# A change to a kernel

A Trainium2 kernel in raw Bass. Each change is traced through the code before it is run; then its result is given, and at the end why.

## The inputs

From the reference program:

~~~python
D_MODEL = 1024
BATCH = 1
SEQ = 256
DEPTH = 1
CHUNK = 64
MEM_LEN = 256
FOX_HEADS = 8
FOX_HEAD_DIM = 64
FOX_WIDTH = FOX_HEADS * FOX_HEAD_DIM
POOL_WIDTH = D_MODEL - FOX_WIDTH
POOL_WINDOWS = (2, 4, 8, 16)
POOL_GROUPS = len(POOL_WINDOWS)
POOL_GROUP_DIM = POOL_WIDTH // POOL_GROUPS
IN_COLS = 3 * FOX_WIDTH + POOL_WIDTH + FOX_HEADS
MEM_HEADS = 4
MEM_HEAD_DIM = 128
MEM_WIDTH = MEM_HEADS * MEM_HEAD_DIM
D_FF = ((-(-8 * D_MODEL // 3) + 255) // 256) * 256
Q_BLOCK = 128
EPS = 1e-6
DEPTH_2 = 2
N_A_LAYERS = DEPTH_2 // 2
N_B_LAYERS = DEPTH_2 - N_A_LAYERS
HEAD_DIM = 64
N_HEADS = D_MODEL // (2 * HEAD_DIM)
D_FF_2 = 2816
CONV_WIDTH = 3
NORM_EPS = 1e-6
_drawn_inputs = setup_inputs
def setup_inputs(seed=0):
    out = dict(first_inputs(seed))
    for name, value in second_inputs(seed + 1).items():
        if name != "x":
            out[name + "_2"] = value
    return out
def setup_inputs(seed=0):
    import zlib
    import numpy as np
    out = dict(_drawn_inputs(seed))
    spreads = {}
    factors = {'g_q_fox': 3.135,
     'g_k_fox': 3.151,
     'g_mem_q': 6.713,
     'g_mem_kv': 4.337,
     'g_q_mem': 6.553,
     'g_k_mem': 6.325,
     'g_ffn': 5.26,
     'kv_norm_g_2': 28.392,
     'attn_subln_g_2': 39.512,
     'norm_g_2': 6.601,
     'attn_lambda_2': 8.0}
    for name, (base, spread) in spreads.items():
        noise = np.random.default_rng([zlib.crc32(name.encode()), seed]).standard_normal(out[name].shape)
        drawn = base * np.exp(spread * noise) if base else spread * noise
        out[name] = __import__('jax').numpy.asarray(drawn.astype(out[name].dtype))
    for name, factor in factors.items():
        out[name] = (out[name] * factor).astype(out[name].dtype)
    return out
~~~

## The kernel

This version passes the check below. Parts that the changes do not touch are left out, as marked.

~~~python
import math
from contextlib import ExitStack
import numpy as np
import concourse.bass as bass
from concourse import mybir
F32 = mybir.dt.float32
F32R = mybir.dt.float32r
ALU = mybir.AluOpType
ACT = mybir.ActivationFunctionType
AX = mybir.AxisListType
P = 128
S = 256
TOKS = S // P
D = 1024
KD = D // P
HALF = 512
# ... lines 17 to 24 left out
RING = 3
UNIT = 2048
U_IN, U_MK, U_OUT, U_MV0, U_MQ, U_MV1, U_MO = 0, 8, 10, 14, 15, 17, 18
# ... lines 28 to 60 left out
def build(nc, a, out):
# ... lines 62 to 65 left out
    with ctx:
        def sb(name, shape, dt=F32):
            return ctx.enter_context(nc.sbuf_tensor(name, shape, dt))
        def sem(name):
            return ctx.enter_context(nc.semaphore(name))
        raw = [sb(f"w_raw{s}", [P, UNIT]) for s in range(RING)]
# ... lines 72 to 77 left out
        Z = sb("Z", [P, TOKS, 4 * HALF])
# ... lines 79 to 91 left out
        work = sb("work", [P, 4096])
        junk = sb("junk", [P, HALF])
        tmp = sb("tmp", [P, TOKS, HALF])
# ... lines 95 to 129 left out
        scores = [work[:, 384 * i:384 * i + 384] for i in range(4)]
        probs = [work[:, 1536 + 384 * i:1920 + 384 * i] for i in range(4)]
        pT = [work[:, 3072 + 512 * i:3584 + 512 * i] for i in range(2)]
        gate = work[:, 0:512].rearrange("p (t c) -> p t c", t=2)
        actn = work[:, 512:1024].rearrange("p (t c) -> p t c", t=2)
        uT = work[:, 1024:1024 + 4 * (S + 2)].rearrange("p (k t) -> p k t", k=4)
        convx = QT
        qz_g = [QT[:, :, :].rearrange("p (c m) t -> p m c t", m=2),
                Z[:, :, 0:D].rearrange("p m (c t) -> p m c t", c=4)]
        mprobs = [work[:, 512 * i:512 * i + 512] for i in range(4)]
        PAD = 8
        pool_rows = Z[:, :, 0:2 * (PAD + S)].rearrange("p t (g c) -> p t g c", g=2)
        poolT = [pool_rows[:, g // 2, g % 2, :] for g in range(4)]
        kt_hi = KT[:, 4:8, :].rearrange("p c t -> p (c t)")
        win = [kt_hi[:, (PAD + S) * i:(PAD + S) * (i + 1)] for i in range(2)]
        win16 = [Z[:, i, 2 * (PAD + S):3 * (PAD + S)] for i in range(2)]
        wmean = kt_hi[:, 2 * (PAD + S):2 * (PAD + S) + S]
        mixT = gpost[:, :].rearrange("p (g t) -> p g t", g=4)
        osq = Z[:, :, 2 * HALF:3 * HALF]
        conv_places = [Z[:, :, 0:512], Z[:, :, 512:1024], Z[:, :, 1024:1536], Z[:, :, 1536:2048],
                       nat[:, :, 0:512], nat[:, :, 512:1024]]
        k_nat = [Z[:, :, 0:512], Z[:, :, 512:1024]]
        q_nat = [Z[:, :, 1024:1536], Z[:, :, 1536:2048]]
        B = [ctx.enter_context(nc.psum_tensor(f"B{i}", [P, HALF], F32)) for i in range(6)]
        T = [ctx.enter_context(nc.psum_tensor(f"T{i}", [P, HALF], F32)) for i in range(2)]
        PAIR = [(B[0], B[1]), (B[2], B[3]), (B[4], B[5])]
        TURN = [T[0], T[1], B[4], B[5]]
        TURN_LATE = [T[0], T[1], B[2], B[3]]
        TURN_MEM = [T[1], B[5], B[4], B[2]]
        def turn_banks(name):
            return {"ffn0": TURN_MEM, "ffn4": TURN_LATE}.get(name, TURN)
        GU = PAIR[2]
        FILL = PAIR[1]
        OUTP = (PAIR[0], PAIR[1])
        MQB, MVB = PAIR[0], PAIR[1]
        MO0, MO1 = (B[2], B[3]), (B[0], B[1])
        MOP = ((MO0[0], MO1[0]), (MO0[1], MO1[1]))
        F0 = (B[3], B[0])
        AO = (PAIR[0], PAIR[2])
# ... lines 169 to 174 stand in the diff
        in_id, in_small, in_const = sem("ident_in"), sem("small_in"), sem("const_in")
        in_gain, in_xgain = sem("gain_rows_in"), sem("mix_gain_row_in")
        gain_T, gain_ok = sem("gains_turned"), sem("gains_ready")
        post_in = sem("post_gain_in")
        mem_t, mem_hi, mem_lo = sem("mem_chunks_turned"), sem("mem_T_hi_written"), sem("mem_T_lo_written")
        mo_t, mo_hi, mo_lo = sem("mem_out_turned"), sem("mem_out_T_hi_written"), sem("mem_out_T_lo_written")
        mix_t, mix_hi, mix_lo = sem("fox_out_turned"), sem("fox_T_hi_written"), sem("fox_T_lo_written")
        pool_hi, pool_lo = sem("pool_T_hi_written"), sem("pool_T_lo_written")
        fill_tok0 = sem("fill_group_tok0_done")
        mv_tok0 = sem("memory_values_tile0_done")
        t_done, xt_hi, xt_lo = sem("chunk_turned"), sem("xt_hi_written"), sem("xt_lo_written")
        ssq, rstd = sem("row_squares_summed"), sem("row_rstd_ready")
        h_up = sem("h_part_updated")
        tok0_done = sem("sum_tok0_half_done")
        mq_tok0 = sem("memory_queries_tok0_done")
        ev_a, ev_d = sem("group_evacuated_tok0"), sem("group_evacuated_tok1")
        hn_sq, hn_sum, hn_r, hn_x = sem("head_squared"), sem("head_summed"), sem("head_rstd"), sem("head_normed")
        ht, ht_a, ht_d = sem("heads_turned"), sem("heads_T_bank0_out"), sem("heads_T_bank1_out")
        wf_hi_s, wf_lo_s = sem("wf_hi_written"), sem("wf_lo_written")
        f_done, f_raw, f_out = sem("f_product"), sem("f_product_out"), sem("f_logit_out")
        f_act, f_log = sem("f_exp_ln"), sem("f_log_ready")
        c_done, c_out, c_hi = sem("cumsum_done"), sem("cumsum_out"), sem("cumsum_hi_written")
        logf_0, sel_ok = sem("log_f_zeroed"), sem("selectors_ready")
        pt_done, pt_out = sem("pool_turned"), sem("pool_T_out")
        mixed_ok, py_done = sem("pool_mixed"), sem("pool_product")
        mixed16_ok, pads16_ok = sem("widest_window_mixed"), sem("widest_window_pads_zero")
        at_s, at_x, at_e, at_r, at_c, at_v = (sem("scores_done"), sem("row_max_ready"),
                                                    sem("exp_done"), sem("probs_turned"), sem("probs_T_out"),
                                                    sem("values_done"))
        at_o, at_a = sem("attention_out"), sem("diff_probs_ready")
        pads_ok = sem("pool_pads_zero")
        eps_l = sem("eps_sum2_ready")
        kv_t, kv_hi, kv_lo = sem("kv_chunks_turned"), sem("kv_T_hi_written"), sem("kv_T_lo_written")
        q_t, q_hi, q_lo = sem("q_chunks_turned"), sem("q_T_hi_written"), sem("q_T_lo_written")
        ao_t, ao_hi, ao_lo = sem("head_pair_turned"), sem("head_pair_T_hi_written"), sem("head_pair_T_lo_written")
        qz_ok = sem("query_halves_zeroed")
# ... lines 211 to 222 left out
        EV_IN, EV_MEMKV, EV_CIN, EV_K, EV_Q0, EV_V0, EV_Q1, EV_V1 = 0, 4, 6, 12, 14, 15, 16, 17
        EV_P = EV_IN + 3
        SLOTS = ((2, 3), (3, 2), (1, 1), (2, 1), (1, 1), (2, 1), (1, 1), (1, 3))
        HN_D = 5
        FILL_Q, FILL_V = ((3, 3), (3, 4)), ((2, 3), (3, 3), (2, 1), (2, 0))
        @block.sync
        def _(sp):
            def load(u, slot, parts):
                if not (isinstance(u, int) and u < RING):
                    sp.wait_ge(*((w0_lo, 4 * u - 8) if isinstance(u, int) and u < RING + 2 else (w_lo, u - RING - 1)))
                for dst, src in parts:
                    sp.dma_start(dst, src).then_inc(w_loaded[slot], 16)
            def k_unit(u, w, k0, col):
                v = w.rearrange("(k p) f -> p k f", p=P)
                r = raw[u % RING][:, :].rearrange("p (k c) -> p k c", k=4)
                load(u, u % RING, [(r[:, i:i + 2, :], v[:, k0 + i:k0 + i + 2, col:col + HALF]) for i in (0, 2)])
            def ffn(u0, w_gu, w_dn):
                gu = w_gu.rearrange("(k p) f -> p k f", p=P)
                def up(j, u, slot, k0):
                    r = raw[slot][:, :].rearrange("p (k c) -> p k c", k=4)
                    load(u, slot, [(r[:, :, 0:256], gu[:, k0:k0 + 4, bass.ds(j * 256, 256)]),
                                   (r[:, :, 256:512], gu[:, k0:k0 + 4, bass.ds(j * 256 + FF, 256)])])
                def down(j, u, slot):
                    rows = w_dn[bass.ds(j * 256, 256), :].rearrange("(k p) f -> p k f", p=P)
                    load(u, slot, [(raw[slot][:, D * k:D * k + D], rows[:, k, :]) for k in range(2)])
                up(0, u0, u0 % RING, 0)
                up(0, u0 + 1, (u0 + 1) % RING, 4)
                def step(i):
                    up(i + 1, u0 + 2 + 3 * i, (u0 + 2) % RING, 0)
                    up(i + 1, u0 + 3 + 3 * i, (u0 + 3) % RING, 4)
                    down(i, u0 + 4 + 3 * i, (u0 + 4) % RING)
                with sp.Fori(0, FJ - 2) as i:
                    step(i)
                step(FJ - 2)
                down(FJ - 1, u0 + 32, (u0 + 32) % RING)
            def k_groups(u0, w, cols):
                for g, col in enumerate(cols):
# ... lines 260 to 270 stand in the diff
            k_groups(U_MK, a["w_mem_kv"][0], (0,))
            for n, (k0, col) in enumerate(((4, 0), (4, 512), (0, 0), (0, 512))):
                k_unit(U_OUT + n, a["w_out"][0], k0, col)
            k_unit(U_MV0, a["w_mem_kv"][0], 0, 512)
            k_groups(U_MQ, a["w_mem_q"][0], (0,))
            k_unit(U_MV1, a["w_mem_kv"][0], 4, 512)
            k_unit(U_MO, a["w_mem_out"][0], 0, 0)
            k_unit(U_MO + 1, a["w_mem_out"][0], 0, 512)
            ffn(U_FFN[0], a["w_gate_up"][0], a["w_down"][0])
            ffn(U_FFN[1], a["ffn_w_gu_2"][0, 0], a["ffn_w_down_2"][0, 0])
            k_groups(U_CIN, a["conv_w_in_2"][0], (0, 1024, 2048, 1536, 2560, 512))
            k_groups(U_COUT, a["conv_w_out_2"][0], (0, 512))
            ffn(U_FFN[2], a["ffn_w_gu_2"][0, 1], a["ffn_w_down_2"][0, 1])
            ffn(U_FFN[3], a["ffn_w_gu_2"][1, 0], a["ffn_w_down_2"][1, 0])
            k_groups(U_K, a["w_kv_2"], (0, 512))
            k_groups(U_Q0, a["attn_w_q_2"][0], (0,))
            k_groups(U_V0, a["w_kv_2"], (1024,))
            k_groups(U_Q1, a["attn_w_q_2"][0], (512,))
            k_groups(U_V1, a["w_kv_2"], (1536,))
            for n, (k0, col) in enumerate(((0, 0), (0, 512), (4, 0), (4, 512))):
                k_unit(U_O + n, a["attn_w_o_2"][0], k0, col)
            ffn(U_FFN[4], a["ffn_w_gu_2"][1, 1], a["ffn_w_down_2"][1, 1])
            for t in range(TOKS):
                for half in range(2):
                    sp.wait_ge(h_up, h_ready("out", t, half))
                    sp.dma_start(out[0, t * P:t * P + P, half * HALF:half * HALF + HALF],
                                 h[:, t, half * HALF:half * HALF + HALF]).then_inc(out_done, 16)
            sp.wait_ge(out_done, 64)
        @block.gpsimd
        def _(pool):
            steps = [0]
            def link(ins):
                steps[0] += 1
                ins.then_inc(pool_step, 1)
                pool.wait_ge(pool_step, steps[0])
            for o, n in ((G_MEMKV, "g_mem_kv"), (G_MEMQ, "g_mem_q"), (G_FFN, "g_ffn")):
                pool.dma_start(grow2[o - G_ROWS1:o - G_ROWS1 + 8, :],
# ... lines 308 to 323 left out
            with nc.allow_non_contiguous_dma(reason="8 columns of w_in"):
                pool.dma_start(wf[:, :, :], a["w_in"][0].rearrange("(k p) f -> p k f", p=P)[:, :, 2048:2056])\
# ... lines 326 to 429 left out
        def _(act):
            act.dma_start(ident[:, :], a["c_ident"]).then_inc(in_id, 16)
            act.dma_start(grow2[0:8, :], a["g_mix"][0].rearrange("(k c) -> k c", c=P)).then_inc(in_xgain, 16)
            def split(u, slot, n, to=None):
# ... lines 434 to 438 left out
                act.activation(whi[slot if to is None else to][:, :], raw[slot][:, :], ACT.Copy).then_inc(w_hi, 1)
# ... lines 440 to 443 left out
            def turned_hi(name, gain_cols, t, k0=0, k1=KD):
                for k in range(k0, min(k1, CHUNKS[name])):
# ... lines 446 to 448 left out
                    act.activation(xhi[:, k, t * P:t * P + P], turn_banks(name)[k // 2][:, (k % 2) * P:(k % 2) * P + P], ACT.Copy,
                                   scale=gains[:, g:g + 1]).then_inc(xt_hi, 1)
            def tok_squares(stat, src, t, waits):
                for half in range(2):
# ... lines 453 to 456 left out
                    act.activation(junk[:, :], src(t, half), ACT.Square, scale=math.sqrt(MEAN[stat] / D),
                                   accum_out=SS[:, ST[stat], t, half:half + 1]).then_inc(ssq, 1)
            def h_squares(stat, reader, t):
                waits = [(in_x[t], 16)] * 2 if reader == "x" else [(h_up, h_ready(reader, t, half)) for half in range(2)]
                tok_squares(stat, lambda t, half: h[:, t, half * HALF:half * HALF + HALF], t, waits)
# ... lines 462 to 474 left out
            def evac(e, u_last, dst, pair, stat):
                act.wait_ge(w_used, u_last + 1)
                act.wait_ge(rstd, 2 * ST[stat] + 1)
                act.activation(dst, pair[0][:, :], ACT.Copy, scale=RS[:, ST[stat], 0:1]).then_inc(ev_a, 1)
# ... lines 479 to 484 left out
            def heads_out(n, dst, gain_col=None, scale=1.0, bank=T[0]):
                act.wait_ge(ht, 2 * n + 1)
                g = scale if gain_col is None else gains[:, gain_col:gain_col + 1]
                act.activation(dst, bank[:, :].rearrange("p (c t) -> p c t", c=2), ACT.Copy, scale=g)\
                    .then_inc(ht_a, 1)
            def mem_round_hi(r):
                t, k0 = r // 2, 4 * (r % 2)
                act.wait_ge(mem_t, r + 1)
                for j in range(4):
                    g = G_MEMKV + k0 + j
                    act.activation(yhi[:, k0 + j, t * P:t * P + P], T[1][:, j * P:j * P + P], ACT.Copy,
                                   scale=gains[:, g:g + 1]).then_inc(mem_hi, 1)
            def mem_squares(t):
                tok_squares("mem", lambda t, half: nat[:, t, half * HALF:half * HALF + HALF], t, [(in_mem[t], 16)] * 2)
            def fill_evac(g, dst, stat):
                act.wait_ge(fill_tok0, g + 1)
                act.wait_ge(rstd, 2 * ST[stat] + 1)
                act.activation(dst, FILL[0][:, :], ACT.Copy, scale=RS[:, ST[stat], 0:1]).then_inc(ev_a, 1)
            def fox_queries_out():
                act.wait_ge(ht, 2 * HT_QF + 1)
                act.wait_ge(qz_ok, 2)
                for m in range(2):
                    r = slice(m * FOX_DH, m * FOX_DH + FOX_DH)
                    ins = act.activation(qz_g[0][r, m, 0:2, :], T[0][r, :].rearrange("p (c t) -> p c t", c=2), ACT.Copy,
                                         scale=gains[r, G_QF:G_QF + 1])
                ins.then_inc(ht_a, 1)
            def probs_out(r0, i, cols, bank=None):
                act.wait_ge(at_r, r0 + i + 1)
                if i >= 2:
                    act.wait_ge(at_v, r0 + i - 1)
                src = T[i % 2] if bank is None else bank
                act.activation(pT[i % 2][:, 0:cols], src[:, 0:cols], ACT.Copy).then_inc(at_c, 1)
            def causal_exp(x0, i, src, sign=1.0):
                act.wait_ge(at_x, x0 + 2 * i + 2)
                for t, c0, c1 in ((0, 0, 128), (1, 128, 384)):
                    col = 2 * i + t
                    act.activation(probs[i % 4][:, c0:c1], src[:, c0:c1], ACT.Exp,
                                   bias=nmax[:, col:col + 1], scale=sign, accum_out=lsum[:, col:col + 1]).then_inc(at_e, 1)
            def fox_exp(i):
# ... lines 524 to 529 stand in the diff
                    turned_hi("x", lambda k: G_MIX + k, 0, k, k + 2)
                    act.wait_ge(in_w0[k // 2], 16)
                c = slice(k % 4 * HALF, k % 4 * HALF + HALF)
                act.activation(whi[k // 4][:, c], raw[k // 4][:, c], ACT.Copy).then_inc(w0_hi, 1)
            h_squares("h0", "x", 0)
            turned_hi("x", lambda k: G_MIX + k, 1)
            split_at(2)
            h_squares("h0", "x", 1)
            for t in range(TOKS):
                act.dma_start(nat[:, t, :], a["mem"][0, t * P:t * P + P, :]).then_inc(in_mem[t], 16)
            act.wait_ge(in_small, 64)
            act.activation(wfhi[:, :, :], wf[:, :, :], ACT.Copy).then_inc(wf_hi_s, 1)
            split_at(3)
            evac(EV_IN, 1, Z[:, 0, 0:512], PAIR[0], "h0")
            act.wait_ge(sel_ok, 2)
            head_square(0, Z[:, :, 0:512], EV_IN)
            act.wait_ge(f_done, 1)
            act.activation(fT[:, :], T[0][0:FOX_H, 0:S], ACT.Copy).then_inc(f_raw, 1)
            split_at(4, 5)
            act.wait_ge(f_out, 3)
            act.activation(fl[:, 2, :], fl[:, 1, :], ACT.Exp, scale=-1.0).then_inc(f_act, 1)
            act.wait_ge(lam_ok, 2)
            act.activation(lam4[:, 2:4], lam4[:, 0:2], ACT.Exp).then_inc(lam_ok, 1)
            act.wait_ge(f_act, 1)
            act.activation(fl[:, 3, :], fl[:, 2, :], ACT.Ln, bias=1.0).then_inc(f_act, 1)
            evac(EV_IN + 1, 3, Z[:, 0, 512:1024], PAIR[1], "h0")
            act.wait_ge(gain_ok, 6)
            fox_queries_out()
            head_square(1, Z[:, :, 512:1024], EV_IN + 1)
            split_at(6)
            mem_round_hi(0)
            split_at(7)
            act.wait_ge(c_done, 1)
            act.activation(cT[0:CK, :], B[3][0:CK, 0:S], ACT.Copy).then_inc(c_hi, 1)
            evac(EV_IN + 2, 5, Z[:, 0, 1536:2048], PAIR[2], "h0")
            heads_out(HT_KF, KT[:, 0:2, :], G_KF)
            split_at(8)
            fox_exp(0)
            for i in range(FOX_H):
# ... lines 569 to 578 left out
                elif i == 2:
                    act.wait_ge(pt_done, 1)
                    act.activation(pool_rows[:, 0, :, PAD:PAD + S], T[1][:, :].rearrange("p (c t) -> p c t", c=2), ACT.Copy)\
# ... lines 582 to 588 left out
                elif i == 6:
                    act.wait_ge(py_done, 1)
                    act.wait_ge(w_used, U_IN + 8)
                    for g in range(4):
                        act.activation(xhi[:, 4 + g, :], B[g // 2][:, g % 2 * S:g % 2 * S + S], ACT.Copy,
                                       scale=gains[:, G_POOL + g:G_POOL + g + 1]).then_inc(pool_hi, 1)
            fill_evac(1, nat[:, 0, HALF:D], "mem")
            split_at(12)
            head_square(2, nat[:, :, HALF:D], EV_MEMKV)
            for t in range(TOKS):
                act.wait_ge(mix_t, t + 1)
                act.activation(xhi[:, 0:4, t * P:t * P + P], T[t][:, :].rearrange("p (k c) -> p k c", k=4), ACT.Copy)\
# ... lines 601 to 603 left out
            heads_out(HT_KM, memKT[:, 0:2, :], G_KM, bank=B[4])
            split_at(15)
            def query_squares(t):
# ... lines 607 to 609 left out
                act.activation(SQ[:, t * HALF:t * HALF + HALF], MQB[t][:, :], ACT.Square,
                               scale=RS[:, ST["h1"], t:t + 1]).then_inc(hn_sq, 1)
            def mem_exp(t, g):
                act.wait_ge(at_x, M_X + 2 * t + g + 1)
                for i in (2 * g, 2 * g + 1):
                    col = MEM_H * t + i
                    act.activation(mprobs[i][:, t * S:t * S + S], B[4 + g][:, i % 2 * S:i % 2 * S + S], ACT.Exp,
                                   bias=nmax[:, col:col + 1], accum_out=lsum[:, col:col + 1]).then_inc(at_e, 1)
            def mem_probs_out(t):
                if t:
                    act.wait_ge(at_v, FOX_H + 2)
                for g in range(2):
                    act.wait_ge(at_r, M_R + 2 * t + g + 1)
                    act.activation(pT[g][:, :], T[g][:, :], ACT.Copy).then_inc(at_c, 1)
            def mem_out_hi(t):
                act.wait_ge(mo_t, t + 1)
                act.activation(xhi[:, 0:4, t * P:t * P + P], T[1 - t][:, :].rearrange("p (k c) -> p k c", k=4), ACT.Copy)\
# ... lines 627 to 635 left out
            act.activation(QT[:, 0:4, 0:P], T[0][:, :].rearrange("p (c t) -> p c t", c=4), ACT.Copy,
# ... lines 637 to 644 left out
            act.activation(memV[:, 0, :], MVB[0][:, :], ACT.Copy, scale=RS[:, ST["mem"], 0:1]).then_inc(ev_a, 1)
# ... lines 646 to 658 left out
            def kv_round_hi(r):
                t, k0 = r // 2, 4 * (r % 2)
                act.wait_ge(kv_t, r + 1)
                for j in range(4):
                    g = G_KV + k0 + j
                    ins = act.activation(yhi[:, k0 + j, t * P:t * P + P], T[1][:, j * P:j * P + P], ACT.Copy,
                                         scale=gains[:, g:g + 1])
                ins.then_inc(kv_hi, 1)
            def ffn(f, stat, reader, gain, k0=0, kv=False):
# ... lines 668 to 678 left out
                def act_out(j, hi=ahi[:, :]):
                    act.wait_ge(act_t, FJ * f + j + 1)
                    act.activation(hi, T[0][:, :], ACT.Copy).then_inc(act_hi, 1)
# ... lines 682 to 712 left out
            def conv_u_out(p):
# ... lines 714 to 719 left out
                act.activation(uT[:, 2 * p % 4:2 * p % 4 + 2, 2:2 + S], u, ACT.Copy)
                for k in (2 * p, 2 * p + 1):
                    ins = act.activation(convx[:, k, :], u[:, k % 2, :], ACT.Copy,
                                         scale=gains[:, G_CONV + 16 + k:G_CONV + 17 + k])
                ins.then_inc(conv_u, 1)
            def conv_hi(p):
                act.wait_ge(conv_x, p + 1)
                act.wait_ge(w_used, U_CIN + 11 if p < 2 else U_CIN + 12)
                act.activation(xhi[:, 2 * p:2 * p + 2, :], convx[:, 2 * p:2 * p + 2, :], ACT.Copy).then_inc(xt_hi, 2)
# ... lines 729 to 753 left out
            def q_round_hi(j):
                act.wait_ge(q_t, j + 1)
                for c in range(2):
                    g = n2(1, 2) + 2 * j + c
                    ins = act.activation(xhi[:, 2 * j + c, :], T[j % 2][:, c * S:c * S + S], ACT.Copy,
                                         scale=gains[:, g:g + 1])
                ins.then_inc(q_hi, 1)
            def queries_out(g, bank):
                act.wait_ge(ht, 2 * (HT_QD + g) + 1)
                act.wait_ge(qz_ok, 2 * g + 4)
                for m in range(2):
                    r = slice(m * DIFF_DH, m * DIFF_DH + DIFF_DH)
                    for c in range(2):
                        ins = act.activation(qz_g[g][r, m, c, :], bank[r, c * S:c * S + S], ACT.Copy,
# ... lines 768 to 780 left out
            heads_out(HT_KD, KT[:, 0:2, :], bank=B[4])
# ... lines 782 to 788 left out
            evac(EV_V0, U_V0 + 1, VD[:, 0, 0:HALF], PAIR[0], "h6")
            def o_squares(p):
# ... lines 791 to 793 left out
                act.activation(osq[:, p % 2, :], B[p][:, :], ACT.Square).then_inc(hn_sq, 1)
            def heads_hi(p):
                act.wait_ge(ao_t, p + 1)
                act.activation(xhi[:, 2 * p:2 * p + 2, :], T[1][:, :].rearrange("p (c t) -> p c t", c=2), ACT.Copy,
# ... lines 798 to 828 left out
            evac(EV_V1, U_V1 + 1, VD[:, 0, HALF:D], PAIR[1], "h6")
# ... lines 830 to 849 left out
        def _(dve):
# ... lines 851 to 855 left out
            def split(u, slot, to=None):
                dve.wait_ge(w_hi, u - 1)
                o = slot if to is None else to
                dve.tensor_tensor(wlo[o][:, :], raw[slot][:, :], whi[o][:, :].bitcast(F32), ALU.subtract)\
# ... lines 860 to 883 left out
                split_at(u0 + 2)
            def evac(e, u_last, dst, pair, stat):
                dve.wait_ge(w_used, u_last + 1)
                dve.wait_ge(rstd, 2 * ST[stat] + 2)
                dve.tensor_scalar(dst, pair[1][:, :], RS[:, ST[stat], 1:2], None, ALU.mult).then_inc(ev_d, 1)
            def head_sum(n, heads, dh):
                dve.wait_ge(hn_sq, n + 1)
                dve.tensor_reduce(HS[:, n, 0:TOKS * heads], SQ[:, :].rearrange("p (h d) -> p h d", d=dh), AX.X, ALU.add)\
                    .then_inc(hn_sum, 1)
            def head_scale(n, x, heads, dh):
                dve.wait_ge(hn_r, n + 1)
                v = x.rearrange("p t (h d) -> p t h d", d=dh)
                for t in range(TOKS):
                    r = HR[:, n, t * heads:(t + 1) * heads].unsqueeze(2).to_broadcast([P, heads, dh])
                    dve.tensor_tensor(v[:, t], v[:, t], r, ALU.mult).then_inc(hn_x, 1)
            def heads_out(n, dst, gain_col=None, scale=1.0, bank=T[1]):
                dve.wait_ge(ht, 2 * n + 2)
                g = scale if gain_col is None else gains[:, gain_col:gain_col + 1]
                dve.tensor_scalar(dst, bank[:, :].rearrange("p (c t) -> p c t", c=2), g, None, ALU.mult)\
                    .then_inc(ht_d, 1)
            def h_update(reader, u_last, t, pairs=PAIR):
                for half in range(2):
                    dve.wait_ge(*((w_used, u_last + 1) if t else (tok0_done, 2 * H_UP[reader] + half + 1)))
                    part = h[:, t, half * HALF:half * HALF + HALF]
                    dve.tensor_tensor(part, part, pairs[half][t][:, :], ALU.add).then_inc(h_up, 1)
            def post_update(b, stat, reader, t, pairs=PAIR):
                if t == 0:
                    dve.wait_ge(post_in, 16 * (b + 1))
                else:
                    dve.wait_ge(h_up, h_ready(reader, 0, 1))
                for half in range(2):
                    c = slice(half * HALF, half * HALF + HALF)
                    dve.wait_ge(ssq, 4 * ST[stat] + 2 * t + half + 1)
                    ins = dve.tensor_tensor(tmp[:, half, :], pairs[half][t][:, :], gpost[:, c], ALU.mult)
                link(ins)
                dve.wait_ge(rstd, 2 * ST[stat] + t + 1)
                for half in range(2):
# ... lines 921 to 926 stand in the diff
            dve.memset(qz_g[0][FOX_DH:P, 0], 0.0).then_inc(qz_ok, 1)
            dve.memset(qz_g[0][0:FOX_DH, 1], 0.0).then_inc(qz_ok, 1)
            dve.wait_ge(gain_T, 1)
            dve.tensor_copy(gains[:, G_MIX:G_MIX + 8], T[0][:, 0:8]).then_inc(gain_ok, 1)
            dve.wait_ge(gain_ok, 2)
            def mem_round_lo(r):
                t, k0 = r // 2, 4 * (r % 2)
                dve.wait_ge(mem_hi, 4 * r + 4)
                for j in range(4):
                    g, x = G_MEMKV + k0 + j, slice(t * P, t * P + P)
                    dve.scalar_tensor_tensor(out=ylo[:, k0 + j, x], in0=T[1][:, j * P:j * P + P],
                                             scalar=gains[:, g:g + 1], in1=yhi[:, k0 + j, x].bitcast(F32),
                                             op0=ALU.mult, op1=ALU.subtract).then_inc(mem_lo, 1)
            def fill_evac(unit, dst, stat):
                dve.wait_ge(w_used, unit + 1)
                dve.wait_ge(rstd, 2 * ST[stat] + 2)
                dve.tensor_scalar(dst, FILL[1][:, :], RS[:, ST[stat], 1:2], None, ALU.mult).then_inc(ev_d, 1)
            def widest_window():
                src = poolT[3]
                for level in range(4):
                    d = 1 << level
                    dst = win16[level % 2]
                    link(dve.tensor_tensor(dst[:, PAD:PAD + S], src[:, PAD:PAD + S], src[:, PAD - d:PAD + S - d], ALU.add))
                    src = dst
                dve.scalar_tensor_tensor(out=mixT[:, 3, 16:S], in0=src[:, PAD + 16:PAD + S], scalar=1.0 / WINDOWS[3],
                                         in1=poolT[3][:, PAD + 16:PAD + S], op0=ALU.mult, op1=ALU.subtract)
                link(dve.tensor_tensor(src[:, PAD:PAD + 16], src[:, PAD:PAD + 16], cnt16[:, 3, :], ALU.mult))
                dve.tensor_tensor(mixT[:, 3, 0:16], src[:, PAD:PAD + 16], poolT[3][:, PAD:PAD + 16], ALU.subtract)\
                    .then_inc(mixed16_ok, 1)
            def masked_max(i, src, mask, scale):
                for t, c0, c1 in ((0, 0, 128), (1, 128, 384)):
                    col = 2 * i + t
                    dve.tensor_tensor_reduce(out=scores[i % 4][:, c0:c1], in0=src[:, c0:c1], in1=mask[:, c0:c1],
                                             op0=ALU.add, op1=ALU.min, scale=scale, scalar=3.0e38,
                                             accum_out=nmax[:, col:col + 1]).then_inc(at_x, 1)
            def row_max(i, src):
# ... lines 963 to 966 left out
            def fox_max(i):
# ... lines 968 to 970 left out
                masked_max(i, B[i % 2], foxmask, -1.0)
            for k in range(KD):
# ... lines 973 to 975 left out
                c = slice(k % 4 * HALF, k % 4 * HALF + HALF)
                dve.tensor_tensor(wlo[k // 4][:, c], raw[k // 4][:, c], whi[k // 4][:, c].bitcast(F32), ALU.subtract)\
# ... lines 978 to 992 left out
            for i in range(2):
                link(dve.tensor_tensor(work[:, 64 * i:64 * i + DIFF_DH], lamp[:, 2 * i, :], lamp[:, 2 * i + 1, :], ALU.mult))
                dve.reduce_sum(lam4[:, i:i + 1], work[:, 64 * i:64 * i + DIFF_DH], AX.X).then_inc(lam_ok, 1)
# ... lines 996 to 1029 left out
            dve.tensor_tensor(cT[low, :], B[3][low, 0:S], cT[low, :].bitcast(F32), ALU.subtract).then_inc(c_out, 1)
# ... lines 1031 to 1037 left out
            for i in range(FOX_H):
# ... lines 1039 to 1046 left out
                elif i == 1:
                    fill_evac(U_IN + 7, Z[:, 1, 1024:1536], "h0")
# ... lines 1049 to 1063 left out
                elif i == 6:
                    dve.wait_ge(pool_hi, 4)
                    for g in range(4):
                        dve.scalar_tensor_tensor(out=xlo[:, 4 + g, :], in0=B[g // 2][:, g % 2 * S:g % 2 * S + S],
# ... lines 1068 to 1070 left out
            fill_evac(U_MK + 1, nat[:, 1, HALF:D], "mem")
            def values_out(e0, count, v0, heads, dh):
# ... lines 1073 to 1076 left out
                for t in range(TOKS):
                    dve.tensor_tensor(nat[:, t, 0:HALF].rearrange("p (h d) -> p h d", d=dh),
                                      B[4 + t][:, :].rearrange("p (h d) -> p h d", d=dh),
# ... lines 1080 to 1088 left out
            head_scale(2, nat[:, :, HALF:D], MEM_H, MEM_DH)
            split_at(14)
            heads_out(HT_KM, memKT[:, 2:4, :], G_KM, bank=B[5])
            def query_sum(t):
                c = slice(t * MEM_H, t * MEM_H + MEM_H)
                dve.wait_ge(hn_sq, 3 + t + 1)
                dve.tensor_reduce(HS[:, 3, c], SQ[:, t * HALF:t * HALF + HALF].rearrange("p (h d) -> p h d", d=MEM_DH),
                                  AX.X, ALU.add).then_inc(hn_sum, 1)
            def query_scale(t):
                c = slice(t * MEM_H, t * MEM_H + MEM_H)
                dve.wait_ge(hn_r, 3 + t + 1)
                dve.tensor_tensor(Z[:, t, 0:HALF].rearrange("p (h d) -> p h d", d=MEM_DH),
                                  MQB[t][:, :].rearrange("p (h d) -> p h d", d=MEM_DH),
                                  HR[:, 3, c].unsqueeze(2).to_broadcast([P, MEM_H, MEM_DH]), ALU.mult).then_inc(hn_x, 1)
            def mem_max(t, g):
                dve.wait_ge(at_s, M_S + 2 * t + g + 1)
                col = MEM_H * t + 2 * g
                dve.tensor_reduce(nmax[:, col:col + 2], B[4 + g][:, :].rearrange("p (h c) -> p h c", h=2), AX.X, ALU.max,
# ... lines 1107 to 1111 left out
            def mem_out(t):
                c = slice(MEM_H * t, MEM_H * t + MEM_H)
                dve.wait_ge(at_v, FOX_H + 2 * t + 2)
                dve.tensor_tensor(nat[:, t, 0:HALF].rearrange("p (h d) -> p h d", d=MEM_DH),
# ... lines 1116 to 1289 left out
            heads_out(HT_KD, KT[:, 2:4, :], bank=B[5])
# ... lines 1291 to 1297 left out
            evac(EV_V0, U_V0 + 1, VD[:, 1, 0:HALF], PAIR[0], "h6")
# ... lines 1299 to 1317 left out
            def o_norm(p):
                dve.wait_ge(hn_r, HN_D + p + 1)
                r = HR[:, 4, 4 * p:4 * p + 4].rearrange("p (t h) -> p t h", t=TOKS).unsqueeze(3)
                dve.tensor_tensor(nat[:, :, p * S:p * S + S].rearrange("p t (h d) -> p t h d", d=P),
                                  B[p][:, :].rearrange("p (t h d) -> p t h d", t=TOKS, d=P),
# ... lines 1323 to 1329 left out
            def diff_max(m):
                if m < 2 * DIFF_H:
# ... lines 1332 to 1334 left out
                    masked_max(m, B[4 + m % 2], dist, -slopes[m // 2])
# ... lines 1336 to 1363 left out
            evac(EV_V1, U_V1 + 1, VD[:, 1, HALF:D], PAIR[1], "h6")
# ... lines 1365 to 1373 left out
            combine(7)
            o_norm(2)
            heads_lo(2)
            split_at(U_O + 3)
            o_sum(3)
            o_norm(3)
            heads_lo(3)
            split_at(U_O + 4, U_O + 5)
            ffn(4, "h8", "ffn4", n2(1, 4), lambda t: post_update(4, "y4", "ffn4", t, AO))
            for t in range(TOKS):
                post_update(5, "y5", "out", t)
        @block.tensor
        def _(pe):
            def turn(name, t, j, src, waits):
                for w in waits(t, j // 2):
                    pe.wait_ge(*w)
                if t:
                    pe.wait_ge(xt_lo, XT[name] + 2 * j + 2)
                for k in (2 * j, 2 * j + 1):
                    ins = pe.transpose(turn_banks(name)[j][:, (k % 2) * P:(k % 2) * P + P], src[:, t, k * P:k * P + P], ident[:, :])
                ins.then_inc(t_done, 1)
            def product(bank, s, c, k, t, first, last, hi=xhi, lo=xlo):
                x = slice(t * P, t * P + P)
                pe.matmul(bank[:, :], lo[:, k, x], whi[s][:, c], start=first, stop=False)
                pe.matmul(bank[:, :], hi[:, k, x], wlo[s][:, c], start=False, stop=False)
                return pe.matmul(bank[:, :], hi[:, k, x], whi[s][:, c], start=False, stop=last)
            def columns(k):
                return slice(k % 4 * HALF, k % 4 * HALF + HALF)
            def k_unit(u, banks, k0, hi=xhi, lo=xlo):
                pe.wait_ge(w_lo, u - 1)
                for k in range(k0, k0 + 4):
                    for t in range(TOKS):
                        ins = product(banks[t], u % RING, columns(k), k, t, k == 0, k == KD - 1, hi, lo)
                ins.then_inc(w_used, 1)
            def group(u, banks):
                k_unit(u, banks, 0)
                k_unit(u + 1, banks, 4)
# ... lines 1411 to 1416 stand in the diff
                            pe.wait_ge(w0_lo, k + 1)
                        elif t == 0 and k % 4 == 0:
                            pe.wait_ge(w_lo, u + k // 4 - 1)
                        pe.wait_ge(xt_lo, XT[name] + t * KD + k + 1)
                        ins = product(banks[t], home(u + k // 4), columns(k), k, t, k == 0, k == KD - 1)
                        if t and k % 4 == 3:
                            ins.then_inc(w_used, 1)
                        if tok0 and t == 0 and k == KD - 1:
                            ins.then_inc(tok0, 1)
                        if halves and t == 0 and k == 3:
                            turn(name, 0, 2, src, waits)
                            turn(name, 0, 3, src, waits)
                        if t == 0 and k in turn_at:
                            turn(name, 1, 2 * turn_at.index(k), src, waits)
                            turn(name, 1, 2 * turn_at.index(k) + 1, src, waits)
            def last_group(u, banks):
                for t in range(TOKS):
                    for k in range(KD):
                        if t == 0 and k % 4 == 0:
                            pe.wait_ge(w_lo, u + k // 4 - 1)
                        ins = product(banks[t], (u + k // 4) % RING, columns(k), k, t, k == 0, k == KD - 1)
                        if t and k % 4 == 3:
                            ins.then_inc(w_used, 1)
                        if t == 0 and k in (0, KD - 1):
                            ins.then_inc(tok0_done, 1)
            def h_waits(reader):
                return lambda t, half: [(h_up, h_ready(reader, t, half))]
            def evacuated(e):
                pe.wait_ge(ev_a, e + 1)
                pe.wait_ge(ev_d, e + 1)
            def heads_turn(n, src, banks=T):
                for b in range(2):
                    for c in range(2):
                        for t in range(TOKS):
                            col = (2 * b + c) * P
                            ins = pe.transpose(banks[b][:, (2 * c + t) * P:(2 * c + t) * P + P],
# ... lines 1453 to 1465 left out
            def fill(n0, n1):
                for n in range(n0, n1):
                    g, m = n // 16, n % 16
                    u, t, k = U_IN + 6 + n // 8, m % 8 // 4, m // 8 * 4 + m % 4
# ... lines 1470 to 1476 left out
                    elif m == 4 and g:
                        pe.wait_ge(ev_d, EV_P + g)
                    if n == 16:
                        pe.wait_ge(mem_lo, 16)
                    hi, lo = (yhi, ylo) if g else (xhi, xlo)
                    ins = product(FILL[t], u % RING, columns(k), k, t, k == 0, k == KD - 1, hi, lo)
                    if m % 8 == 7:
                        ins.then_inc(w_used, 1)
                    elif m == 11:
                        ins.then_inc(fill_tok0, 1)
            def causal_turn(i, src, done, bank=None):
                for b in range(3):
                    ins = pe.transpose((T[i % 2] if bank is None else bank)[:, b * P:b * P + P], src[:, b * P:b * P + P],
                                       ident[:, :])
                ins.then_inc(done, 1)
            def causal_values(i, out0, out1, v):
                pe.matmul(out0, pT[i % 2][:, 0:P], v[:, 0, :], start=True, stop=True)
                pe.matmul(out1, pT[i % 2][:, P:2 * P], v[:, 0, :], start=True, stop=False)
                pe.matmul(out1, pT[i % 2][:, 2 * P:3 * P], v[:, 1, :], start=False, stop=True).then_inc(at_v, 1)
            def fox_scores(i):
                c, q = i // 2, qz_g[0][:, i % 2, i // 2, :]
                if i >= 2:
                    pe.wait_ge(at_x, 2 * i - 2)
                b = B[i % 2]
                for t, lo, width in ((0, 0, P), (1, P, S)):
                    pe.matmul(b[:, lo:lo + width], q[:, t * P:t * P + P], KT[:, c, 0:width], start=t == 0, stop=False)
                for t, lo, width in ((0, 0, P), (1, P, S)):
                    ins = pe.matmul(b[:, lo:lo + width], selr[i // 4][:, i % 4, :], cT[:, 0:width], start=False, stop=t == 1)
                ins.then_inc(at_s, 1)
            def fox_values(i):
                pe.wait_ge(at_c, i + 1)
                d = slice(64 * i, 64 * i + 64)
                causal_values(i, B[4][:, d], B[5][:, d], Z[:, :, 1536 + 64 * i:1600 + 64 * i])
            def pool_turn(b):
                for c in range(2):
                    for t in range(TOKS):
# ... lines 1513 to 1518 stand in the diff
            pe.wait_ge(gain_ok, 2)
            first_group(U_IN, "x", PAIR[0], h, lambda t, half: [(in_x[t], 16)])
            pe.wait_ge(in_gain, 14 * 16)
            pe.transpose(T[0][:, 0:G_ROWS1], grow1[0:G_ROWS1, :], ident[0:G_ROWS1, 0:G_ROWS1])
            pe.transpose(T[0][:, 128:128 + G_ROWS2], grow2[0:G_ROWS2, :], ident[0:G_ROWS2, 0:G_ROWS2])\
                .then_inc(gain_T, 1)
            k_unit(U_IN + 2, PAIR[1], 0)
            pe.wait_ge(wf_lo_s, 1)
            pe.wait_ge(gain_ok, 4)
            f = T[0][0:FOX_H, 0:S]
            for k in range(KD):
                pe.matmul(f, wfhi[:, k, :], xlo[:, k, :], start=k == 0, stop=False)
                pe.matmul(f, wflo[:, k, :], xhi[:, k, :], start=False, stop=False)
                ins = pe.matmul(f, wfhi[:, k, :], xhi[:, k, :], start=False, stop=k == KD - 1)
            ins.then_inc(f_done, 1)
            for k in range(4, KD):
                if k == 4:
                    pe.wait_ge(w_lo, U_IN + 2)
                if k == 6:
                    pe.wait_ge(f_raw, 1)
                    for t in range(TOKS):
                        ins = pe.transpose(T[1][:, 8 * t:8 * t + 8], fT[:, t * P:t * P + P], ident[0:FOX_H, 0:FOX_H])
                    ins.then_inc(f_done, 1)
                for t in range(TOKS):
                    ins = product(PAIR[1][t], (U_IN + 3) % RING, columns(k), k, t, False, k == KD - 1)
            ins.then_inc(w_used, 1)
            pe.wait_ge(f_out, 2)
            pe.wait_ge(hn_x, 2)
            heads_turn(HT_QF, Z[:, :, 0:512])
            k_unit(U_IN + 4, PAIR[2], 0)
            t_free_heads(HT_QF)
            mem_round(0)
            pe.wait_ge(f_log, 2)
            pe.wait_ge(in_const, 80)
            evacuated(EV_IN + 1)
            for j in range(TOKS):
                ins = pe.matmul(B[3][0:CK, 0:S], logf[:, j, :], tri[:, j, :], start=j == 0, stop=j == 1)
            ins.then_inc(c_done, 1)
            k_unit(U_IN + 5, PAIR[2], 4)
# ... lines 1558 to 1570 left out
            for i in range(FOX_H):
                if i == 7:
# ... lines 1573 to 1576 left out
                    for g in range(4):
                        ins = pe.matmul(B[g // 2][:, g % 2 * S:g % 2 * S + S], wpool[:, g, :], mixT[:, g, :], start=True,
# ... lines 1579 to 1625 left out
            heads_turn(HT_KM, nat[:, :, HALF:D], PAIR[2])
# ... lines 1627 to 1651 left out
            def mem_scores(t, g):
                for i in (2 * g, 2 * g + 1):
                    ins = pe.matmul(B[4 + g][:, i % 2 * S:i % 2 * S + S], QT[:, i, t * P:t * P + P], memKT[:, i, :],
# ... lines 1655 to 1752 left out
            def ffn(f, reader, waits, kv=False):
# ... lines 1754 to 1762 left out
                def down(slot, t, half, first=False, last=False):
                    hi, lo = (last_hi, last_lo) if last else (ahi, alo)
                    for k in range(2):
                        c = slice(k * D + half * HALF, k * D + half * HALF + HALF)
# ... lines 1767 to 1906 left out
            def diff_scores(m):
# ... lines 1908 to 1915 left out
                b = B[4 + m % 2]
# ... lines 1917 to 1920 left out
            def diff_values(i):
                pe.wait_ge(at_c, D_R + i + 1)
                o = B[i // 2][:, :].rearrange("p (t h d) -> p t h d", t=TOKS, d=P)[:, :, i % 2, :]
# ... lines 1924 to 2041 left out
_INS = ["x", "mem", "g_mix", "w_in", "b_forget", "g_q_fox", "g_k_fox", "w_pool", "pool_scale", "w_out", "g_mem_q",
# ... lines 2043 to 2077 left out
~~~

## The check

Each version is built for the chip and then run in the instruction-level simulator with its race detector on. The run must end, and the outputs must be finite and agree with the reference within bounds. A version can fail by a data race, a semaphore race, a deadlock, NaN or inf, wrong values, a read of memory that it has not written, or a refusal by the build. The simulator fills memory that was never written with NaN and refuses most reads of bytes that still belong to an earlier tile. The race detector takes semaphore waits and drains, with what follows from them, as order. Queue order serves between TensorE's matmuls and transposes, except in the row-tile case below; on another engine it does not order a compute instruction's write after an earlier compute instruction's read, whatever the distance. It also counts as data races, when nothing orders them, two engines on one PSUM bank and 32-partition quadrant, reads included; two matmuls from different row tiles of one tiling mode into one bank and quadrant; and two Pool instructions in which different Q7 cores both read or both write the same 16 partitions, the cores being counted from each operand's start partition. A wait on an engine's compute instruction covers its earlier compute instructions. Most reads of SBUF or PSUM bytes last written under another tensor's name are refused, padding included.

## Change 1, to the kernel above

~~~diff
--- before.py
+++ after.py
@@ -169,6 +169,7 @@
         w_loaded = [sem(f"w_loaded{s}") for s in range(RING)]
         w_hi, w_lo, w_used = sem("w_hi_written"), sem("w_lo_written"), sem("w_unit_used")
         in_w0 = [sem(f"w_in_rows{i}_in") for i in range(4)]
+        zero_ok = sem("zeros_ready")
         w0_hi, w0_lo = sem("first_w_hi_written"), sem("first_w_lo_written")
         in_mem = [sem(f"mem_tok{t}_in") for t in range(TOKS)]
         in_x = [sem(f"x_tok{t}_in") for t in range(TOKS)]
@@ -260,11 +261,12 @@
                     k_unit(u0 + 2 * g, w, 0, col)
                     k_unit(u0 + 2 * g + 1, w, 4, col)
             w_in = a["w_in"][0].rearrange("(k p) f -> p k f", p=P)
-            for t in range(TOKS):
-                sp.dma_start(h[:, t, :], a["x"][0, t * P:t * P + P, :]).then_inc(in_x[t], 16)
-                for i in (0, 2):
-                    sp.dma_start(raw[t][:, i * HALF:i * HALF + 2 * HALF].rearrange("p (k c) -> p k c", k=2),
-                                 w_in[:, 4 * t + i:4 * t + i + 2, 0:HALF]).then_inc(in_w0[2 * t + i // 2], 16)
+            for n in range(4):
+                if n % 3 == 0:
+                    sp.dma_start(h[:, n // 3, :], a["x"][0, n // 3 * P:n // 3 * P + P, :]).then_inc(in_x[n // 3], 16)
+                c = n % 2 * 2 * HALF
+                sp.dma_start(raw[n // 2][:, c:c + 2 * HALF].rearrange("p (k c) -> p k c", k=2),
+                             w_in[:, 2 * n:2 * n + 2, 0:HALF]).then_inc(in_w0[n], 16)
             k_unit(U_IN + 2, a["w_in"][0], 0, 512)
             k_unit(U_IN + 3, a["w_in"][0], 4, 512)
             k_groups(U_IN + 4, a["w_in"][0], (1024, 1536))
@@ -524,6 +526,8 @@
                 if i >= 4:
                     act.wait_ge(at_r, i - 3)
                 causal_exp(0, i, scores[i % 4], -1.0)
+            act.wait_ge(zero_ok, 1)
+            act.activation(junk[:, 0:P], work[:, 0:P], ACT.Copy)
             act.wait_ge(gain_ok, 2)
             for k in range(KD):
                 if k % 2 == 0:
@@ -921,6 +925,7 @@
                     c = slice(half * HALF, half * HALF + HALF)
                     dve.scalar_tensor_tensor(out=h[:, t, c], in0=tmp[:, half, :], scalar=RS[:, ST[stat], t:t + 1],
                                              in1=h[:, t, c], op0=ALU.mult, op1=ALU.add).then_inc(h_up, 1)
+            dve.memset(work[:, 0:P], 0.0).then_inc(zero_ok, 1)
             dve.memset(win[0], 0.0).then_inc(pads_ok, 1)
             dve.memset(win[1], 0.0).then_inc(pads_ok, 1)
             dve.memset(gains[:, G_ONE:G_ONE + 1], 1.0).then_inc(gain_ok, 1)
@@ -1411,6 +1416,8 @@
             def first_group(u, name, banks, src, waits, halves=False, tok0=None, turned=False, turn_at=(5, 7)):
                 for j in range(0 if turned else 2 if halves else 4):
                     turn(name, 0, j, src, waits)
+                if u == U_IN:
+                    keep_warm(8)
                 for t in range(TOKS):
                     for k in range(KD):
                         if t == 0 and u == U_IN:
@@ -1513,6 +1520,11 @@
                         col = 1024 + (2 * b + c) * P
                         ins = pe.transpose(T[1][:, (2 * c + t) * P:(2 * c + t) * P + P], Z[:, t, col:col + P], ident[:, :])
                 ins.then_inc(pt_done, 1)
+            def keep_warm(n):
+                for _ in range(n):
+                    pe.matmul(T[1][:, 0:P], work[:, 0:P], work[:, 0:P], start=True, stop=True)
+            pe.wait_ge(zero_ok, 1)
+            keep_warm(16)
             pe.wait_ge(in_id, 16)
             pe.wait_ge(in_xgain, 16)
             pe.transpose(T[0][:, 0:8], grow2[0:8, :], ident[0:8, 0:8]).then_inc(gain_T, 1)
~~~

### Trace

1. Hunks in order.
 - Hunk 1 adds the semaphore `zero_ok`.
 - Hunk 2 rewrites the sync loads of `x` and the first `w_in` rows as one loop over n = 0..3 (`h`, `raw[0]`, `raw[1]`, `in_x`, `in_w0`).
 - Hunk 3 makes ACT wait `zero_ok >= 1` and copy `work[:, 0:P]` to `junk[:, 0:P]`.
 - Hunk 4 adds a DVE memset of `work[:, 0:P]` that increments `zero_ok`.
 - Hunk 5 calls `keep_warm(8)` in `first_group` when `u == U_IN`, after the first turns.
 - Hunk 6 defines `keep_warm` (matmuls of `work` by `work` into `T[1][:, 0:P]`) and runs 16 of them behind a wait on `zero_ok`.

2. Hunk 1 and the counts. The only increment of `zero_ok` is the one memset, by 1. ACT and TensorE both wait `>= 1`, and nothing clears it. One increment meets both waits, so the value is unambiguous. DVE issues the memset as the first of the printed setup lines and it waits on nothing, so neither waiter can be stuck on it by the printed text.

3. Hunk 2 by hand.
 - n=0: `h[:, 0, :]` goes to `in_x[0]`. Then c=0, `raw[0][:, 0:1024]` takes rows `0:2`, on `in_w0[0]`.
 - n=1: c=1024, `raw[0][:, 1024:2048]`, rows `2:4`, `in_w0[1]`.
 - n=2: c=0, `raw[1][:, 0:1024]`, rows `4:6`, `in_w0[2]`.
 - n=3: `h[:, 1, :]` on `in_x[1]`, since 3 // 3 = 1. Then `raw[1][:, 1024:2048]`, rows `6:8`, `in_w0[3]`.
 - The old loop for t=0, i=0 and 2 and t=1, i=0 and 2 gave `in_w0[0]`, `[1]`, `[2]`, `[3]` with rows 0, 2, 4, 6. Every destination, source and semaphore matches; only the place of the second `x` load moves. ACT's `act.wait_ge(in_w0[k // 2], 16)` still names the right piece, each semaphore having one DMA of 16.

4. Hunk 3. Are the bytes of `work[:, 0:P]` written first, under the same name? The memset writes `work` and ACT waits for it. ACT writes `junk`, which `tok_squares` on ACT overwrites as a discarded output; no printed line reads `junk`. The copy is SBUF to SBUF in F32, legal on ScalarE.

5. Later writers of `work[:, 0:P]` against the new readers. DVE writes `work[:, 64 * i:64 * i + DIFF_DH]` for the lambda products.
 - ACT's new read comes before its `w0_hi` increments, and the DVE `wlo` loop, which consumes `whi`, stands before the lambda lines. Its wait lines are left out.
 - TensorE's reads in `keep_warm` come before the t=1 turns, whose results DVE also has to split. Those waits are in left-out lines too, so no fault is claimed there.

6. Hunk 6, operands. `work[:, 0:P]` is a 128 x 128 F32 stationary and moving operand, and the output is 128 F32 columns of one PSUM bank: legal for a matmul into PSUM. `start=True, stop=True` makes each group self-contained. `keep_warm` is defined after `first_group` but before the first call to it, so the name resolves. The first 16 run right after `pe.wait_ge(zero_ok, 1)`, before anything printed has used `T[1]`. The later transposes into `T[1]` are also TensorE, where queue order serves. Nothing else reads `T[1]` by then. Those 16 close.

7. Hunk 5, first trips. The call is `first_group(U_IN, "x", PAIR[0], h, ...)` with `halves=False`, `turned=False`, so the turn loop is `range(4)`. `turn_banks("x")` is `TURN = [T[0], T[1], B[4], B[5]]`.
 - j=0: k=0, 1 into `T[0]` columns 0:128 and 128:256; `t_done` +1.
 - j=1: k=2, 3 into `T[1]` columns 0:128 and 128:256; `t_done` +1.
 - j=2: k=4, 5 into `B[4]`; j=3: k=6, 7 into `B[5]`.
 Then `keep_warm(8)` writes `T[1][:, 0:P]` eight times. That is the very place of chunk k=2 of token tile 0.

8. Does anything let chunk 2 leave `T[1]` before those eight matmuls? Its readers are on ACT: `turned_hi` reads `turn_banks(name)[k // 2][:, (k % 2) * P:...]`, for k=2 `T[1][:, 0:128]`, and for k=3 `T[1][:, 128:256]`. The DVE `xlo` step needs the same turned values; its lines are left out. Between turn j=3 and `keep_warm(8)` TensorE executes no wait: `if u == U_IN:` then the call, and `keep_warm` has only matmuls. The first waits on evacuation, `pe.wait_ge(w0_lo, k + 1)` and `pe.wait_ge(xt_lo, XT[name] + t * KD + k + 1)`, come after it.

9. Could ACT instead be held until the matmuls are done? They carry no `then_inc`. The latest count that precedes them is `t_done` = 4 from j=3. The next `t_done` increment comes from a t=1 turn, issued only after the k=5 product of t=0, which itself waits `xt_lo` for chunks 0 to 5, chunk 2 included. ACT therefore cannot wait for a later `t_done` before reading chunk 2 without stopping the kernel. So no order exists in either direction.

10. Consequence. ACT reads bank `T[1]` over all quadrants while TensorE may write it with nothing ordering the pair. The Trainium skill's PSUM page states that a TensorE write and a ScalarE read on one bank and quadrant collide, with an error and wrong data, whether or not the bytes agree. Chunk 3's read of the same bank is exposed too. Values would also suffer: with the matmuls ahead of the reads, chunk 2 of tile 0 becomes zeros, a finite error in the result.

11. Weighing. Hunks 1, 2 and 4 and the first 16 warm matmuls close. The eight in `first_group` are unordered with the evacuation of `T[1]` on every schedule, so the race detector should meet this before any output comparison. Wrong values rank second, as a consequence of the same lines. The forecast is a data race on PSUM bank `T[1]`.

Verdict before the run: it fails with a data race (chance of passing: 3 in 100).

### Result

The version failed with a data race.

~~~text
PsumBankConflict: PSUM bank conflict (core 0): Activation READ(T1) and the earlier PE WRITE(T1) both use PSUM bank 7, partitions 0-31, and nothing orders them: the earlier instruction is PE instruction #33 and engine Activation is only synchronized with PE instructions through #21.
Prior Instruction I-3436 :  PE Matmult out=[dt.float32@T1_set:[[512, 128], [1, 128]]] in=[dt.float32@work_set:[[4096, 128], [1, 128]], dt.float32@work_set:[[4096, 128], [1, 128]]] start_tensor_calc=True stop_tensor_calc=True tile_size=(128, 128) tile_position=(0, 0) 
Current Instruction I-868 : ACT Activation wait:S[chunk_turned]>=2 out=[dt.float32r@xt_hi_set+512:[[2048, 128], [1, 128]]] in=[dt.float32@T1_set:[[512, 128], [1, 128]], 0, dt.float32@gains_set+122:[[176, 128], [1, 1]], 0] func=ActivationFunctionType.Copy  update:S[xt_hi_written]++1
~~~

## Trying a fix

Steps 7 to 9 found this fault. PE #33 is the eighth matmul of `keep_warm(8)`, after 16 warm matmuls, one gain transpose and eight turns. ACT reads chunk 2 behind `chunk_turned` >= 2, which covers PE through #21 only. The warm output must leave the `TURN` banks.

~~~diff
--- before.py
+++ after.py
@@ -1523,5 +1523,5 @@
             def keep_warm(n):
                 for _ in range(n):
-                    pe.matmul(T[1][:, 0:P], work[:, 0:P], work[:, 0:P], start=True, stop=True)
+                    pe.matmul(B[0][:, 0:P], work[:, 0:P], work[:, 0:P], start=True, stop=True)
             pe.wait_ge(zero_ok, 1)
             keep_warm(16)
~~~

`B[0]` holds nothing yet, and the next writer is the first product, on TensorE with `start=True`. Its evacuation waits for `w_used`, so no other engine shares the bank with a warm matmul. Both warm calls keep their counts and places. The remaining risk is the DVE lambda write to `work` after TensorE's last warm read: its ordering likely comes from left-out waits on the t=1 turned chunks. Chance of passing: 90 in 100.

The patched version failed with a data race.

~~~text
RaceCondition: Single-core race (core 0)
WRITE(junk) without proper synchronization with prior op WRITE(junk) which is Activation instruction #3, but this WRITE is only synchronized with Activation instructions through #0.
Prior Instruction I-859 : ACT Activation wait:S[zeros_ready]>=1 out=[dt.float32@junk_set:[[512, 128], [1, 128]]] in=[dt.float32@work_set:[[4096, 128], [1, 128]], 0, 1, 0] func=ActivationFunctionType.Copy 
Current Instruction I-886 : ACT Activation wait:S[x_tok0_in]>=16 out=[dt.float32@junk_set:[[512, 128], [1, 512]], dt.float32@row_squares_set:[[64, 128], [1, 1]]] in=[dt.float32@h_set:[[2048, 128], [1, 512]], 0, 0.03125, 0] func=ActivationFunctionType.Square  update:S[row_squares_summed]++1
~~~

### A second try, on top of the first

The first fault is gone: the message names no PSUM bank. A second one that it hid now shows, in hunk 3, and step 4 passed over it. The prior instruction, Activation #3, is the added copy into `junk[:, 0:P]`. It carries no increment, so nothing can wait for it. The current one is the first `Square` of `h_squares("h0", "x", 0)`, which writes `junk[:, :]` behind `x_tok0_in` >= 16. That wait covers a load only, so ACT is synchronized through #0. Queue order on ACT was not accepted for this pair of writes. The copy has to signal its completion, and ACT has to wait for it before the squares. `zero_ok` can carry that as a second count: the copy waits for 1 first, so its increment follows the one that TensorE's `>= 1` counts.

~~~diff
--- before.py
+++ after.py
@@ -528,5 +528,6 @@
                 causal_exp(0, i, scores[i % 4], -1.0)
             act.wait_ge(zero_ok, 1)
-            act.activation(junk[:, 0:P], work[:, 0:P], ACT.Copy)
+            act.activation(junk[:, 0:P], work[:, 0:P], ACT.Copy).then_inc(zero_ok, 1)
+            act.wait_ge(zero_ok, 2)
             act.wait_ge(gain_ok, 2)
             for k in range(KD):
~~~

The memset and the copy bring `zero_ok` to 2, and the copy needs only the first count, so ACT cannot hang. Every later ACT write of `junk` then follows a wait that covers the copy. TensorE's wait for 1 is met by the memset, and the second increment is ordered after it. What stays open is DVE's lambda write to `work` against the warm matmuls' reads, which likely rests on left-out waits; the values are untouched. Chance of passing: 88 in 100.

The patched version passed the check.

The run confirms both edits together; the patched version was not run on a chip. All 24 warm matmuls stay. Two phrases go too far. "must leave": a TensorE wait for chunks 2 and 3 before `keep_warm(8)` would also order the bank. "nothing can wait for it": a wait on a later ACT increment covers the copy. The wait stands earlier than needed, ahead of the first splits; before `h_squares` would do. The `work` risk, guessed at left-out lines, did not show.

## Why change 1 failed

Accesses by TensorE and ScalarE to one PSUM bank and 32-partition quadrant need order even where their columns differ, by the check's rule and the Trainium skill's PSUM page. Before the change, TensorE's next write to `T[1]` was a t=1 turn, behind a wait on `xt_lo`.

The second fault has its own rule: under the check, two writes of the same bytes on ACT need a wait that covers the first, or a drain, between them. The added copy was a writer of `junk` with neither before the first squares; before the change, those squares had no earlier write of `junk` to follow.

A run on a chip could go wrong in the bank, if the two accesses meet or the matmul comes first. By that page a collision raises `PSUM_COLLISION` and returns wrong data, and a chunk overwritten before its read is lost in any case. No printed line reads `junk`, so the order of its two writes changes no value that the printed lines use: the second edit serves the check, while the first removes the fault that a chip could meet.

The trace in hindsight. The forecast was right about the first fault. Steps 7 and 8 decided it, and they hold. Step 6 holds for the first 16 matmuls, of which alone it speaks. Step 4 is incomplete: it named `tok_squares` as a later writer of `junk` on the same engine and showed no order between the two writes. The second run refused that pair, so the trace missed a fault, and hunk 3 did not close. Step 9 holds, and the missing increment on the warm matmuls would not have been enough alone: a wait on a later TensorE instruction covers them too, so the argument about the next `t_done` was needed. Step 5 rested on left-out wait lines; the patched version passed with the same reads and writes of `work`, so the check found them ordered.

To carry over. When filler matmuls are put between existing TensorE instructions, check whether another engine may still access their PSUM bank in the same quadrants, which TensorE instruction that engine's wait covers, and whether TensorE waits for that access. When a dummy copy writes a scratch tensor, check that a wait or a drain orders the next write of the same bytes after the copy, even on the same engine.
